# Synchronisation of the expert value sums in PSUM with the Vector engine's residual addition

A Trainium2 kernel in raw Bass, reviewed for correctness before it was run.

## The reference

~~~python
import jax, jax.numpy as jnp
from jax import lax
import numpy as np
D_MODEL = 1024
BATCH = 1
SEQ = 256
DEPTH = 2
N_META = 16
N_A_LAYERS = DEPTH // 2
N_B_LAYERS = DEPTH - N_A_LAYERS
N_HEADS = 8
HEAD_DIM = D_MODEL // N_HEADS
N_KV_HEADS = 2
GROUP = N_HEADS // N_KV_HEADS
ROPE_THETA = 500000.0
IDX_HEADS = 4
IDX_DIM = 64
INDEX_TOPK = 256
Q_BLOCK = 128
PEER_HEADS = 8
PEER_QUERY_DIM = 256
PEER_HALF = PEER_QUERY_DIM // 2
N_KEYS = 128
N_EXPERTS = N_KEYS * N_KEYS
PEER_TOPK = 16
PEER_CHUNK = 128
RMS_EPS = 1e-6
A_Q = N_HEADS * HEAD_DIM
A_K = N_KV_HEADS * HEAD_DIM
A_V = N_KV_HEADS * HEAD_DIM
A_QI = IDX_HEADS * IDX_DIM
A_KI = IDX_DIM
A_WI = IDX_HEADS
A_COLS = A_Q + A_K + A_V + A_QI + A_KI + A_WI
A_SPLITS = [A_Q, A_Q + A_K, A_Q + A_K + A_V, A_Q + A_K + A_V + A_QI, A_Q + A_K + A_V + A_QI + A_KI]
kernel_name = "yoco_dsa_stickbreak_peer_meta"
def rms_norm(x, gain):
    xf = x.astype(jnp.float32)
    y = xf * lax.rsqrt(jnp.mean(xf * xf, axis=-1, keepdims=True) + RMS_EPS)
    return (y * gain.astype(jnp.float32)).astype(x.dtype)
def partial_rope(x, pos):
    d = x.shape[-1]
    r = d // 4
    half = r // 2
    inv = ROPE_THETA ** (-jnp.arange(half, dtype=jnp.float32) * 2.0 / r)
    ang = pos[:, None] * inv[None, :]
    cos = jnp.cos(ang)[None, :, None, :]
    sin = jnp.sin(ang)[None, :, None, :]
    xf = x.astype(jnp.float32)
    x1 = xf[..., :half]
    x2 = xf[..., half:r]
    out = jnp.concatenate([x1 * cos - x2 * sin, x2 * cos + x1 * sin, xf[..., r:]], axis=-1)
    return out.astype(x.dtype)
def to_blocks(a):
    b, t = a.shape[:2]
    a = a.reshape((b, t // Q_BLOCK, Q_BLOCK) + a.shape[2:])
    return jnp.moveaxis(a, 1, 0)
def from_blocks(a):
    a = jnp.moveaxis(a, 0, 1)
    return a.reshape((a.shape[0], a.shape[1] * a.shape[2]) + a.shape[3:])
def dsa_attention(hn, w_in, q_gain, k_gain, w_o, pos, topk):
    b, t, _ = hn.shape
    proj = hn @ w_in
    q, k, v, qi, ki, wi = jnp.split(proj, A_SPLITS, axis=-1)
    q = partial_rope(rms_norm(q.reshape(b, t, N_HEADS, HEAD_DIM), q_gain), pos)
    k = partial_rope(rms_norm(k.reshape(b, t, N_KV_HEADS, HEAD_DIM), k_gain), pos)
    v = v.reshape(b, t, N_KV_HEADS, HEAD_DIM)
    qi = partial_rope(qi.reshape(b, t, IDX_HEADS, IDX_DIM), pos) * (IDX_DIM ** -0.5)
    ki = partial_rope(ki.reshape(b, t, 1, IDX_DIM), pos)[:, :, 0]
    wi = wi * (IDX_HEADS ** -0.5)
    key_pos = jnp.arange(t)
    gather = jax.vmap(lambda a, i: a[i])
    def block(args):
        qb, qib, wib, t0 = args
        qpos = t0 + jnp.arange(Q_BLOCK)
        causal = key_pos[None, :] <= qpos[:, None]
        score = jnp.einsum('bqhd,bsd->bqhs', qib.astype(jnp.float32), ki.astype(jnp.float32))
        score = jnp.einsum('bqhs,bqh->bqs', jax.nn.relu(score), wib.astype(jnp.float32))
        score = jnp.where(causal[None], score, -jnp.inf)
        _, sel = lax.top_k(score, topk)
        valid = sel <= qpos[None, :, None]
        k_sel = gather(k, sel)
        v_sel = gather(v, sel)
        qg = qb.reshape(b, Q_BLOCK, N_KV_HEADS, GROUP, HEAD_DIM)
        logits = jnp.einsum('bqhgd,bqnhd->bqhgn', qg, k_sel).astype(jnp.float32) * (HEAD_DIM ** -0.5)
        logits = jnp.where(valid[:, :, None, None, :], logits, -jnp.inf)
        p = jax.nn.softmax(logits, axis=-1).astype(v.dtype)
        o = jnp.einsum('bqhgn,bqnhd->bqhgd', p, v_sel)
        return o.reshape(b, Q_BLOCK, N_HEADS * HEAD_DIM)
    starts = jnp.arange(t // Q_BLOCK) * Q_BLOCK
    o = lax.map(block, (to_blocks(q), to_blocks(qi), to_blocks(wi), starts))
    return from_blocks(o) @ w_o
def stick_breaking_attention(hn, w_q, w_o, k, v):
    b, t, _ = hn.shape
    q = (hn @ w_q).reshape(b, t, N_KV_HEADS, GROUP, HEAD_DIM)
    key_pos = jnp.arange(t)
    def block(args):
        qb, t0 = args
        qpos = t0 + jnp.arange(Q_BLOCK)
        causal = key_pos[None, :] < qpos[:, None]
        z = jnp.einsum('bqhgd,bshd->bhgqs', qb, k).astype(jnp.float32) * (HEAD_DIM ** -0.5)
        log_keep = jnp.where(causal, jax.nn.log_sigmoid(-z), 0.0)
        between = lax.cumsum(log_keep, axis=4, reverse=True) - log_keep
        a = jnp.where(causal, jnp.exp(jax.nn.log_sigmoid(z) + between), 0.0).astype(v.dtype)
        o = jnp.einsum('bhgqs,bshd->bqhgd', a, v)
        return o.reshape(b, Q_BLOCK, N_HEADS * HEAD_DIM)
    starts = jnp.arange(t // Q_BLOCK) * Q_BLOCK
    o = lax.map(block, (to_blocks(q), starts))
    return from_blocks(o) @ w_o
def peer_ffn(hn, w_q, subkeys, u, v):
    b, t, d = hn.shape
    n = b * t
    xt = hn.reshape(n, d)
    q = (xt @ w_q).reshape(n, PEER_HEADS, 2, PEER_HALF)
    s = jnp.einsum('nhcd,ckd->nhck', q, subkeys).astype(jnp.float32)
    s_top, i_top = lax.top_k(s, PEER_TOPK)
    cand = s_top[:, :, 0, :, None] + s_top[:, :, 1, None, :]
    cand_id = i_top[:, :, 0, :, None] * N_KEYS + i_top[:, :, 1, None, :]
    best, pick = lax.top_k(cand.reshape(n, PEER_HEADS, PEER_TOPK * PEER_TOPK), PEER_TOPK)
    ids = jnp.take_along_axis(cand_id.reshape(n, PEER_HEADS, PEER_TOPK * PEER_TOPK), pick, axis=-1)
    g = jax.nn.softmax(best, axis=-1).astype(hn.dtype)
    n_chunks = n // PEER_CHUNK
    def chunk(args):
        xc, ic, gc = args
        u_sel = u[ic]
        v_sel = v[ic]
        act = jax.nn.gelu(jnp.einsum('cd,ced->ce', xc, u_sel), approximate=False) * gc
        return jnp.einsum('ce,ced->cd', act, v_sel)
    out = lax.map(chunk, (xt.reshape(n_chunks, PEER_CHUNK, d),
                          ids.reshape(n_chunks, PEER_CHUNK, PEER_HEADS * PEER_TOPK),
                          g.reshape(n_chunks, PEER_CHUNK, PEER_HEADS * PEER_TOPK)))
    return out.reshape(b, t, d)
def setup_inputs(seed: int = 0) -> dict:
    key = jax.random.key(seed)
    ks = jax.random.split(key, 20)
    f32 = jnp.float32
    hd = N_HEADS * HEAD_DIM
    def nrm(k, shape, scale):
        return jax.random.normal(k, shape, f32) * scale
    def gain(k, shape):
        return 1.0 + 0.02 * jax.random.normal(k, shape, f32)
    return {
        "x": nrm(ks[0], (BATCH, SEQ, D_MODEL), 1.0),
        "meta_tokens": nrm(ks[1], (N_META, D_MODEL), 1.0),
        "a_norm": gain(ks[2], (N_A_LAYERS, D_MODEL)),
        "a_w_in": nrm(ks[3], (N_A_LAYERS, D_MODEL, A_COLS), D_MODEL ** -0.5),
        "a_q_norm": gain(ks[4], (N_A_LAYERS, HEAD_DIM)),
        "a_k_norm": gain(ks[5], (N_A_LAYERS, HEAD_DIM)),
        "a_w_o": nrm(ks[6], (N_A_LAYERS, hd, D_MODEL), hd ** -0.5),
        "kv_norm": gain(ks[7], (D_MODEL,)),
        "kv_w": nrm(ks[8], (D_MODEL, 2 * N_KV_HEADS * HEAD_DIM), D_MODEL ** -0.5),
        "b_norm": gain(ks[9], (N_B_LAYERS, D_MODEL)),
        "b_w_q": nrm(ks[10], (N_B_LAYERS, D_MODEL, hd), D_MODEL ** -0.5),
        "b_w_o": nrm(ks[11], (N_B_LAYERS, hd, D_MODEL), hd ** -0.5),
        "ffn_norm": gain(ks[12], (DEPTH, D_MODEL)),
        "peer_w_q": nrm(ks[13], (DEPTH, D_MODEL, PEER_HEADS * PEER_QUERY_DIM), D_MODEL ** -0.5),
        "peer_subkeys": nrm(ks[14], (DEPTH, 2, N_KEYS, PEER_HALF), PEER_HALF ** -0.5),
        "peer_u": nrm(ks[15], (DEPTH, N_EXPERTS, D_MODEL), D_MODEL ** -0.5),
        "peer_v": nrm(ks[16], (DEPTH, N_EXPERTS, D_MODEL), 0.1),
    }
def reference(x, meta_tokens, a_norm, a_w_in, a_q_norm, a_k_norm, a_w_o, kv_norm, kv_w,
              b_norm, b_w_q, b_w_o, ffn_norm, peer_w_q, peer_subkeys, peer_u, peer_v):
    b, s, d = x.shape
    t = s + N_META
    t_pad = -(-t // Q_BLOCK) * Q_BLOCK
    h = jnp.concatenate([jnp.broadcast_to(meta_tokens[None].astype(x.dtype), (b, N_META, d)), x], axis=1)
    h = jnp.pad(h, ((0, 0), (0, t_pad - t), (0, 0)))
    pos = jnp.arange(t_pad, dtype=jnp.float32)
    topk = min(INDEX_TOPK, s // 4)
    shared_k = None
    shared_v = None
    for layer in range(DEPTH):
        if layer < N_A_LAYERS:
            h = h + dsa_attention(rms_norm(h, a_norm[layer]), a_w_in[layer], a_q_norm[layer],
                                  a_k_norm[layer], a_w_o[layer], pos, topk)
        else:
            j = layer - N_A_LAYERS
            h = h + stick_breaking_attention(rms_norm(h, b_norm[j]), b_w_q[j], b_w_o[j], shared_k, shared_v)
        h = h + peer_ffn(rms_norm(h, ffn_norm[layer]), peer_w_q[layer], peer_subkeys[layer],
                         peer_u[layer], peer_v[layer])
        if layer == N_A_LAYERS - 1:
            kv = (rms_norm(h, kv_norm) @ kv_w).reshape(b, t_pad, 2 * N_KV_HEADS, HEAD_DIM)
            shared_k, shared_v = jnp.split(kv, 2, axis=2)
    return h[:, N_META:N_META + s]
_drawn_inputs = setup_inputs
def setup_inputs(seed=0):
    import zlib
    import numpy as np
    out = dict(_drawn_inputs(seed))
    spreads = {}
    factors = {'a_q_norm': 8.0, 'a_k_norm': 8.0, 'kv_norm': 4.544, 'b_norm': 8.0, 'ffn_norm': 5.525}
    for name, (base, spread) in spreads.items():
        noise = np.random.default_rng([zlib.crc32(name.encode()), seed]).standard_normal(out[name].shape)
        drawn = base * np.exp(spread * noise) if base else spread * noise
        out[name] = __import__('jax').numpy.asarray(drawn.astype(out[name].dtype))
    for name, factor in factors.items():
        out[name] = (out[name] * factor).astype(out[name].dtype)
    return out
~~~

## The kernel before

This version failed with a data race:

~~~text
PsumBankConflict: PSUM bank conflict (core 0): DVE READ(banks) and the earlier PE WRITE(banks) both use PSUM bank 0, partitions 0-31, and nothing orders them: the earlier instruction is PE instruction #4114 and engine DVE is only synchronized with PE instructions through #4111. Two engines may not access one 2048-byte PSUM bank within the same 32-partition quadrant at the same time, reads included and whether or not their bytes overlap (here partitions 0-127 on PE and 0-127 on DVE): the bank is one single-ported RAM per partition and the hardware does not arbitrate. On trn2 the NEFF runs to completion and NRT reports TRAINIUM_NC_ERROR_TYPE_PSUM_COLLISION (NRT_EXEC_COMPLETED_WITH_ERR, code 1004), a colliding read can return corrupted data and a colliding Activation or DVE write is mostly dropped; measured for every pairing of a PE write, an Activation read or write and a DVE read or write in one block, clean across quadrants and across banks. Order the two with a semaphore wait, or put them on different banks. (neuron-cc's scheduler fences such pairs, in a pass concourse does not run; Tile serializes the accesses to each PSUM bank.)
Prior Instruction I-11029 :  PE Matmult out=[dt.float32@banks_set+288:[[4096, 128], [1, 144]]] in=[dt.float32@experts_set+34544:[[34816, 128], [1, 144]], dt.float32@ring_set+3074:[[6144, 128], [8, 128]]] start_tensor_calc=False stop_tensor_calc=True tile_size=(128, 128) tile_position=(0, 0) 
[cut]
~~~

Parts that the change does not touch are left out, as marked.

~~~python
from contextlib import ExitStack
import concourse.bass as bass
from concourse import mybir
F32 = mybir.dt.float32
U32 = mybir.dt.uint32
ALU = mybir.AluOpType
ACT = mybir.ActivationFunctionType
AX = mybir.AxisListType
P = 128
D = 1024
KC = D // P
META = 16
NT = [META, P, P]
OFF = [0, META, META + P]
T = META + 2 * P
KEYS = [META, META + P, T]
HEADS = 8
KV = 2
GROUP = HEADS // KV
IDX_HEADS = 4
TOPK = 64
Q_COLS = HEADS * 128
A_COLS = 1860
NKEYS = 128
SEL = 16
SCALE = 128.0 ** -0.5
IDX_SCALE = 1.0 / 16.0
EPS = 1e-6
NEG = -1.0e30
MASKED = -3.0e38
TAKEN = -3.4e38
TAKEN_BELOW = -3.2e38
SLOTS = 3
LIFTED = 3
DOTB = 4
GB = 3
HALF = NKEYS // 2
GT = 8
STREAM = ([("awo", s) for s in range(4)] + [("pq0", s) for s in range(8)] +
# ... lines 40 to 43 left out
FIRST = {}
for _n, (_k, _s) in enumerate(STREAM):
    FIRST.setdefault(_k, _n)
BY_DVE = ("u0", "u1")
PARTS = [4 if k in BY_DVE else 1 for k, _ in STREAM]
LANDED = [16 * sum(PARTS[m] for m in range(n % SLOTS, n + 1, SLOTS)) for n in range(len(STREAM))]
BY_PE = [sum(k not in BY_DVE for k, _ in STREAM[:n]) for n in range(len(STREAM) + 1)]
LIFTS = [2 * sum(k in BY_DVE for k, _ in STREAM[:n]) for n in range(len(STREAM) + 1)]
# ... lines 52 to 58 left out
def build(nc, x, meta, a_norm, a_w_in, a_q_norm, a_k_norm, a_w_o, kv_norm, kv_w, b_norm, b_w_q, b_w_o,
          ffn_norm, peer_w_q, peer_subkeys, peer_u, peer_v, rope, out):
    with ExitStack() as ctx:
        def sb(name, cols, dt=F32):
            return ctx.enter_context(nc.sbuf_tensor(name, [P, cols], dt))
        def sem(name):
            return ctx.enter_context(nc.semaphore(name))
        bank = ctx.enter_context(nc.psum_tensor("banks", [P, 8, 512], F32))
        big = sb("experts", NKEYS * T)
        M = big[:, :].rearrange("p (b t) -> p b t", t=T)
# ... lines 69 to 77 left out
        LW = lw_t[:, :].rearrange("p (s t k) -> p s t k", s=2, t=GT)
        rw_t = sb("one_hot_1", 2 * GT * HALF)
        RW = rw_t[:, :].rearrange("p (s t k) -> p s t k", s=2, t=GT)
        id_t = sb("ids_T", 3 * T)
        IDT = id_t[:, :].rearrange("p (m t) -> p m t", t=T)
# ... lines 83 to 92 left out
        PJ = [part(14880 + 1920 * i, 1920).rearrange("p (b d) -> p b d", d=P) for i in range(3)]
        TMP = part(20640, 1280)
        XN = part(21920, 3 * D).rearrange("p (i d) -> p i d", d=D)
        SQ = part(24992, KC * T).rearrange("p (c n) -> p c n", n=T)
        MS, RT, RS = (part(27168 + T * m, T) for m in range(3))
        V = part(27984, 3 * 256).rearrange("p (i d) -> p i d", d=256)
# ... lines 99 to 104 left out
        LATER = part(34432, T + 1)
        BIAS0 = part(34705, META)
        RO = part(22000, 3 * 48).rearrange("p (i c) -> p i c", c=48)
# ... lines 108 to 110 left out
        SCW = {1: (5120, 288), 2: (5408, 544)}
        BI = {1: (5952, 144), 2: (6096, 272)}
# ... lines 113 to 125 left out
        QT = part(0, 16 * T).rearrange("p (m t) -> p m t", t=T)
        QM = part(16 * T, 256).rearrange("p (k m) -> p k m", k=2)
        S0 = part(21760, 17 * 256).rearrange("p (r k) -> p r k", k=256)
        S1 = part(26112, 256)
        CAND = part(26368, 2048).rearrange("p (h n) -> p h n", n=256)
        CAND2 = part(28416, 256)
        TOP = part(28672, 256).rearrange("p (h n) -> p h n", n=32)
        TOPI = part(28928, 256).bitcast(U32).rearrange("p (h n) -> p h n", n=32)
        TOPF = part(29184, 256).rearrange("p (h n) -> p h n", n=32)
        BEST = part(29440, 128).rearrange("p (h n) -> p h n", n=SEL)
        PICK = part(29568, 128).bitcast(U32).rearrange("p (h n) -> p h n", n=SEL)
        PKA = part(29696, 256).bitcast(U32).rearrange("p (m h n) -> p m h n", m=2, n=SEL)
        PKF = part(29952, 256).rearrange("p (m h n) -> p m h n", m=2, n=SEL)
        OH = part(30208, 2048).rearrange("p (h k a) -> p h k a", k=SEL, a=SEL)
        IDF = part(32256, 384).rearrange("p (m n) -> p m n", n=P)
        GE = part(32640, 128).rearrange("p (h n) -> p h n", n=SEL)
        ZB = part(32768, 384).rearrange("p (m n) -> p m n", n=P)
        BD = part(33152, 128)
        XSEL = part(33280, META)
        GS = part(33296, 16)
        MI = part(33312, 48).rearrange("p (m n) -> p m n", n=SEL)
        OUT = part(0, 2 * D).rearrange("p (i d) -> p i d", d=D)
        qg, kg = part(22144, P), part(22272, P)
        WI = part(22400, 12).rearrange("p (i h) -> p i h", i=3)
# ... lines 150 to 219 left out
        s_gm = sem("s_gm")
        s_v = sem("s_v")
        s_ot = sem("s_ot")
        s_fina = sem("s_fina")
# ... lines 224 to 227 left out
        TURN = {1: 1, 0: 2, 2: 3}
        PJN = {1: 1, 2: 2, 0: 3}
        UNIT = {(0, 1, 0): 0, (0, 1, 1): 1, (0, 0, 0): 2, (0, 0, 1): 3, (0, 2, 0): 4, (0, 2, 1): 5,
                (1, 1, 0): 6, (1, 1, 1): 7, (1, 2, 0): 8, (1, 2, 1): 9}
        PTD = {(0, 1, 0): 1, (0, 1, 1): 2, (0, 2, 0): 3, (0, 2, 1): 4,
               (1, 1, 0): 5, (1, 1, 1): 6, (1, 2, 0): 7, (1, 2, 1): 8}
        LOW = [0, 0, 0, META]
        MSB = [0, 0, 7, 0]
        GAIN = {"a": 0, "kv": 1, "b": 2, "f0": 3, "f1": 4}
        OUTS = [[("a", xT, 0)], [("f0", xT, 0)], [("kv", xT2, 0), ("b", xT, META)], [("f1", xT, META)]]
        XTC = [0, 8, 16, 32, 40]
        GROUPS = [list(range(2, 18)) + [0, 1] + list(range(18, 34)), list(range(2, 34))]
        NG = [len(g) for g in GROUPS]
        ROUTED = [3, 5]
        SCORES = [9, 17]
        IDS = {(0, 1): 1, (0, 0): 2, (0, 2): 3, (1, 1): 4, (1, 2): 5}
        EXP_AFTER = [{1: 23, 0: 27, 2: 55}, {1: 23, 2: 51}]
        IDS_AFTER = [{1: 27, 0: 31, 2: 59}, {1: 27, 2: 55}]
# ... lines 246 to 331 left out
        def _(pool):
# ... lines 333 to 372 left out
            one_hots(0, 1)
            pool.wait_ge(s_v, 8)
            mask()
            one_hots(1, 0)
            one_hots(1, 1)
        @block.scalar
        def _(act):
            c = Chain(act, s_actc)
            A = act.activation
# ... lines 382 to 534 left out
        def _(dve):
# ... lines 536 to 602 left out
                    return
                b = 2 if i == 1 else 6
                dve.tensor_copy(kT[:, :, o:o + n], bank[:, b, 0:256].rearrange("p (h n) -> p h n", n=n))
                dve.tensor_copy(qiT[i][:, :, :], bank[:, b, 256:512].rearrange("p (h n) -> p h n", n=n))
                dve.tensor_copy(kiT[:, o:o + n], bank[:, b + 1, 0:n]).then_inc(s_qkd, 1)
            def later(i, strict):
                a = P + META - OFF[i] + strict
                return LATER[:NT[i], a:a + KEYS[i]]
            def select(i):
                keys = KEYS[i]
                r4 = heads_at(R0[i], i)
                sc, wk = (part(SCW[i][0] + keys * m, keys) for m in range(2))
                bias = part(*BI[i])
                dve.wait_ge(s_relu, i)
                dve.wait_ge(s_later, 1)
                c.do(ts(sc, r4[:, 0, :], WI[:, i, 0:1], None, ALU.mult))
                for h in range(1, IDX_HEADS):
                    c.do(stt(sc, r4[:, h, :], WI[:, i, h:h + 1], sc, ALU.mult, ALU.add))
                c.do(tt(sc, sc, later(i, 0), ALU.min))
                for r in range(TOPK // 8):
                    src, dst = (sc, wk) if r % 2 == 0 else (wk, sc)
                    c.do(dve.max(m8, src))
                    c.do(dve.match_replace(dst, m8, src, TAKEN))
                c.do(ts(bias, dst, TAKEN_BELOW, NEG, ALU.is_gt, ALU.mult))
                c.do(tt(bias, bias, later(i, 0), ALU.min))
            def soft_a(l, i, g):
                n, keys, u = NT[i], KEYS[i], UNIT[l, i, g]
                z = logits_at(l, i, g)[:n]
                dve.wait_ge(s_logit, u + 1)
                if l == 0:
                    r = 12 * u
                    bias = part(*BI[i])[:n, :] if i else BIAS0[:n, :]
                    stt(z, logit_banks(l, i, g), SCALE, bias.unsqueeze(1).broadcast_to([n, GROUP, keys]),
                        ALU.mult, ALU.add).then_inc(s_zread, 1)
                    dve.wait_ge(s_zread, u + 1)
                    c.do(dve.reduce_max(red[:n, r:r + 4], z, AX.X))
                    tt(z, z, red[:n, r:r + 4].unsqueeze(2).broadcast_to([n, GROUP, keys]), ALU.subtract).then_inc(s_e1, 1)
                else:
                    ts(z, logit_banks(l, i, g), SCALE, None, ALU.mult).then_inc(s_zread, 1)
                    dve.wait_ge(s_zread, u + 1)
                    stt(heads_at(E1[i, g], i), z, -1.0, z, ALU.mult, ALU.max).then_inc(s_e1, 1)
            def soft_b(l, i, g):
                n, keys, u = NT[i], KEYS[i], UNIT[l, i, g]
                z = logits_at(l, i, g)[:n]
                dve.wait_ge(s_e2, u + 1)
                if l == 0:
                    r = 12 * u
                    c.do(dve.reduce_sum(red[:n, r + 4:r + 8], z, AX.X))
                    c.do(dve.reciprocal(red[:n, r + 8:r + 12], red[:n, r + 4:r + 8]))
                    tt(z, z, red[:n, r + 8:r + 12].unsqueeze(2).broadcast_to([n, GROUP, keys]), ALU.mult).then_inc(s_prob, 1)
                    return
                e, cs = heads_at(E1[i, g], i), heads_at(C1[i, g], i)
                c.do(stt(e, z, 0.0, e, ALU.max, ALU.add))
                later_keys = later(i, 1).unsqueeze(1).broadcast_to([n, GROUP, keys])
                c.do(stt(e, later_keys, 0.0, e, ALU.is_gt, ALU.mult))
                for h in range(GROUP):
                    ins = dve.tensor_tensor_scan(cs[:, h, :][:, ::-1], one[:, :].broadcast_to([n, keys]),
                                                 e[:, h, :][:, ::-1], 0.0, ALU.mult, ALU.add)
                c.do(ins)
                c.do(tt(z, z, cs, ALU.subtract))
                tt(z, z, later_keys, ALU.min).then_inc(s_e3, 1)
            def turned(l, i, g):
                n = NT[i]
                dve.wait_ge(s_PTp, UNIT[l, i, g] + 1)
                for j in range(i):
                    ins = dve.tensor_copy(weights_at(l, i, g)[:NT[j], j, :], turn_out(i, g, j, NT[j]))
                ins.then_inc(s_PTd, 1)
            def res(l):
                lo = META * l
                for m in range(KC):
                    dve.wait_ge(s_wo, 8 * l + m + 1)
                    tt(hT[:, m, lo:], hT[:, m, lo:], bank[:, m, :T - lo], ALU.add).then_inc(s_ht, 1)
            def queries(l):
                lo = META * l
                for m in range(1, 16, 2):
                    dve.wait_ge(s_pq, 16 * l + m + 1)
                    dve.tensor_copy(QT[:, m, lo:], bank[:, m % 8, :T - lo]).then_inc(s_qtd, 1)
            def lift(l, b):
                gb, n = NKEYS * l + b, FIRST[("u0", "u1")[l]] + b // 2
                dve.wait_ge(s_slot[n % SLOTS], LANDED[n])
                if gb >= LIFTED:
                    dve.wait_ge(s_dot, gb - LIFTED + 1)
                dve.transpose(lifted[:, gb % LIFTED, :].rearrange("p (c r i) -> p c r i", c=KC, r=4),
                              ring[:, n % SLOTS, D * (b % 2):D * (b % 2) + D].rearrange("p (r j c) -> p c r j", r=4, c=KC)).then_inc(s_lift, 1)
            def best_keys(l, i, h):
                row, at = {0: 16, 1: h, 2: 8 + h}[i], SCORES[l - 1] if l else 0
                dve.wait_ge(s_sc, at + (row // 2 + 1 if i else 9))
                for k in range(2):
                    ins = dve.max(TOP[:, h, 16 * k:16 * k + 8], S0[:, row, P * k:P * k + P])
                c.do(ins)
                for k in range(2):
                    top = TOP[:, h, 16 * k:16 * k + 8]
                    dve.max_index(TOPI[:, h, 16 * k:16 * k + 8], top, S0[:, row, P * k:P * k + P])
                    ins = dve.match_replace(S1[:, P * k:P * k + P], top, S0[:, row, P * k:P * k + P], TAKEN)
                c.do(ins)
                for k in range(2):
                    ins = dve.max(TOP[:, h, 16 * k + 8:16 * k + 16], S1[:, P * k:P * k + P])
                c.do(ins)
                for k in range(2):
                    dve.max_index(TOPI[:, h, 16 * k + 8:16 * k + 16], TOP[:, h, 16 * k + 8:16 * k + 16], S1[:, P * k:P * k + P])
            def candidates(n):
                a = TOP[:, 0:n, 0:16].unsqueeze(3).broadcast_to([P, n, SEL, SEL])
                b = TOP[:, 0:n, 16:32].unsqueeze(2).broadcast_to([P, n, SEL, SEL])
                c.do(tt(CAND[:, 0:n, :].rearrange("p h (a b) -> p h a b", a=SEL), a, b, ALU.add))
            def best_pairs(h):
                c.do(dve.max(BEST[:, h, 0:8], CAND[:, h, :]))
                dve.max_index(PICK[:, h, 0:8], BEST[:, h, 0:8], CAND[:, h, :])
                c.do(dve.match_replace(CAND2, BEST[:, h, 0:8], CAND[:, h, :], TAKEN))
                c.do(dve.max(BEST[:, h, 8:16], CAND2))
                dve.max_index(PICK[:, h, 8:16], BEST[:, h, 8:16], CAND2)
            def decode(l, i):
                n, no = HEADS if i else 1, IDS[l, i]
                tt(GE[:, 0:n, :], BEST[:, 0:n, :], BEST[:, 0:n, 0:1].broadcast_to([P, n, SEL]), ALU.subtract).then_inc(s_ge, 1)
                dve.wait_ge(s_ge, no)
                ts(PKA[:, 0, 0:n, :], PICK[:, 0:n, :], 4, None, ALU.logical_shift_right)
                ts(PKA[:, 1, 0:n, :], PICK[:, 0:n, :], 15, None, ALU.bitwise_and)
                c.do(dve.tensor_copy(TOPF[:, 0:n, :], TOPI[:, 0:n, :]))
                c.do(dve.tensor_copy(PKF[:, :, 0:n, :], PKA[:, :, 0:n, :]))
                found = IDF if i else MI
                if i and no > 1:
                    dve.wait_ge(s_idp, no - 1)
                for m in range(2):
                    c.do(tt(OH[:, 0:n], PKF[:, m, 0:n, :].unsqueeze(3).broadcast_to([P, n, SEL, SEL]),
                            iota[:, 0:SEL].unsqueeze(1).unsqueeze(1).broadcast_to([P, n, SEL, SEL]), ALU.is_equal))
                    c.do(tt(OH[:, 0:n], OH[:, 0:n],
                            TOPF[:, 0:n, 16 * m:16 * m + 16].unsqueeze(2).broadcast_to([P, n, SEL, SEL]), ALU.mult))
                    c.do(dve.reduce_sum(found[:, m, :].rearrange("p (h k) -> p h k", k=SEL), OH[:, 0:n], AX.X))
                dve.wait_ge(s_gexp, no)
                c.do(dve.reduce_sum(GS[:, 0:n], GE[:, 0:n, :], AX.X))
                c.do(dve.reciprocal(GS[:, 8:8 + n], GS[:, 0:n]))
                ins = tt(found[:, 2, :].rearrange("p (h k) -> p h k", k=SEL), GE[:, 0:n, :],
                         GS[:, 8:8 + n].unsqueeze(2).broadcast_to([P, n, SEL]), ALU.mult)
                if i:
                    ins.then_inc(s_dec, 1)
                    return
                c.do(ins)
                dve.wait_ge(s_rows, 1)
                for m in range(3):
                    ins = tt(ZB[:, m, :].rearrange("p (h k) -> p h k", k=SEL), MI[:, m, :].unsqueeze(1).broadcast_to([P, HEADS, SEL]),
                             BD.rearrange("p (h k) -> p h k", k=SEL), ALU.mult)
                ins.then_inc(s_dec, 1)
            def one_hot(l, hf, n):
                gg, q = group_no(l, hf, n), GROUPS[l][n]
                dve.wait_ge(s_idT, ids_ready(l, q))
                if gg >= 2:
                    dve.wait_ge(s_g, gg - 1)
                tt(RW[:, gg % 2], iota[:, HALF * hf:HALF * hf + HALF].unsqueeze(1).broadcast_to([P, GT, HALF]),
                   IDT[:, 0, GT * q:GT * q + GT].unsqueeze(2).broadcast_to([P, GT, HALF]), ALU.is_equal).then_inc(s_R, 1)
            def gate(l, hf, n):
                gg, q = group_no(l, hf, n), GROUPS[l][n]
                dve.wait_ge(s_g, gg + 1)
                dve.wait_ge(s_h, NKEYS * l + HALF * (hf + 1))
                m = M[:, HALF * hf:HALF * hf + HALF, GT * q:GT * q + GT]
                tt(m, m, gate_out(gg), ALU.mult).then_inc(s_gm, 1)
            def route(l, i, b):
                if i == 0:
                    best_keys(l, 0, 0)
                    candidates(1)
                    best_pairs(0)
                    decode(l, 0)
                    for _ in range(4):
                        lift(l, b)
                        b += 1
                    return b
                for h in range(HEADS):
                    best_keys(l, i, h)
                    lift(l, b)
                    lift(l, b + 1)
                    b += 2
                candidates(HEADS)
                for h in range(HEADS):
                    best_pairs(h)
                    lift(l, b)
                    b += 1
                decode(l, i)
                for _ in range(4):
                    lift(l, b)
                    b += 1
                return b
            def experts(l):
                b = 0
                for i in (1, 0, 2) if l == 0 else (1, 2):
                    b = route(l, i, b)
                for b in range(b, HALF):
                    lift(l, b)
                one_hot(l, 0, 0)
                for b in range(HALF, NKEYS):
                    lift(l, b)
                    for n in turns(b - 1 - HALF, NG[l]) if b > HALF else ():
                        if n:
                            gate(l, 0, n - 1)
                        if n + 1 < NG[l]:
                            one_hot(l, 0, n + 1)
                gate(l, 0, NG[l] - 1)
                one_hot(l, 1, 0)
                one_hot(l, 1, 1)
                for n in range(NG[l]):
                    gate(l, 1, n)
                    if n + 2 < NG[l]:
                        one_hot(l, 1, n + 2)
                for m in range(KC):
                    dve.wait_ge(s_v, 8 * l + m + 1)
                    for a, z, b in v_out(l, m):
                        ins = tt(hT[:, m, a:z], hT[:, m, a:z], b, ALU.add)
                    ins.then_inc(s_ht, 1)
            dve.wait_ge(s_tr, 1)
            dve.tensor_copy(skT[:, :, :], bank[:, 1, :].rearrange("p (m k) -> p m k", k=P)).then_inc(s_setup, 1)
            dve.wait_ge(s_const, 1)
            for m in range(KC):
                dve.wait_ge(s_xt, m + 1)
                dve.tensor_copy(hT[:, m, :], bank[:, m, :T]).then_inc(s_ht, 1)
            norm(0)
            dve.wait_ge(s_rope, 64)
            project(1)
            project(2)
            qk(1)
            project(0)
            qk(0)
            k_out(1)
            k_out(0)
            qk(2)
            select(1)
            k_out(2)
            for g in range(2):
                soft_a(0, 1, g)
            for g in range(2):
                soft_b(0, 1, g)
            for g in range(2):
                soft_a(0, 0, g)
                turned(0, 1, g)
            for g in range(2):
                soft_b(0, 0, g)
            select(2)
            for g in range(2):
                soft_a(0, 2, g)
            for g in range(2):
                soft_b(0, 2, g)
            for g in range(2):
                turned(0, 2, g)
            res(0)
            norm(1)
            queries(0)
            experts(0)
            norm(2)
            dve.wait_ge(s_kv, 1)
            for i in range(3):
                ins = dve.tensor_copy(V[:NT[i], i, :], bank[:NT[i], 2 + i, 0:256])
            ins.then_inc(s_kvd, 1)
            dve.wait_ge(s_later, 2)
            soft_a(1, 1, 0)
            soft_a(1, 1, 1)
            soft_a(1, 2, 0)
            for g in range(2):
                soft_b(1, 1, g)
            for g in range(2):
                turned(1, 1, g)
            soft_a(1, 2, 1)
            for g in range(2):
                soft_b(1, 2, g)
            for g in range(2):
                turned(1, 2, g)
            res(1)
            norm(3)
            queries(1)
            experts(1)
            for i in (1, 2):
                dve.wait_ge(s_ot, 2 * i)
                dve.tensor_copy(halves(i, 1), out_bank(i, 1)).then_inc(s_find, 1)
        @block.tensor
        def _(pe):
            mm = pe.matmul
            def put(dst, src):
                n = src.shape[0]
                return pe.transpose(dst, src, ident[:n, :n])
            def landed(kind, s):
                n = FIRST[kind] + s
                pe.wait_ge(s_slot[n % SLOTS], LANDED[n])
                return ring[:, n % SLOTS, :]
            def means(k):
                lo = LOW[k]
                for m in range(KC):
                    pe.wait_ge(s_sq, 8 * k + m + 1)
                    ins = mm(bank[:, MSB[k], :T - lo], one[:, :].broadcast_to([P, P]), SQ[:, m, lo:],
                             start=m == 0, stop=m == KC - 1)
                ins.then_inc(s_ms, 1)
            def project(m, i):
                n, o, b = NT[i], OFF[i], 0 if i == 1 else 4
                for k, (a, z) in enumerate(((0, 512), (512, 1024), (1024, 1536), (1536, A_COLS) if i else (1792, 1856))):
                    ins = mm(bank[:n, b + k, :z - a], xT[:, m, o:o + n], w_in[:, m, a:z], start=m == 0, stop=m == KC - 1)
                if m == KC - 1:
                    ins.then_inc(s_proj, 1)
            def qk_t(i):
                n, pj = NT[i], PJ[i]
                pe.wait_ge(s_roped, TURN[i])
                if i == 2:
                    pe.wait_ge(s_qk, TURN[0])
                    pe.wait_ge(s_qkd, TURN[0])
                b = 0 if i == 1 else 4
                for k, h in enumerate((0, 1, 2, 3, 4, 5, 6, 7, 8, 9, 12, 13, 14) if i else (0, 1, 2, 3, 4, 5, 6, 7, 8, 9, 14)):
                    a = n * k if i or k < 8 else 512 + n * (k - 8)
                    ins = put(bank[:, b + a // 512, a % 512:a % 512 + n], pj[:n, h, :])
                ins.then_inc(s_qkT, 1)
            def index(i):
                pe.wait_ge(s_qk, TURN[i])
                pe.wait_ge(s_qkd, TURN[2 if i == 2 else 0])
                for h in range(IDX_HEADS):
                    r = slice(64 * (h % 2), 64 * (h % 2) + 64)
                    ins = mm(bank[:, 4 * (i - 1) + h, :KEYS[i]], qiT[i][r, h // 2, :], kiT[r, :KEYS[i]], start=True, stop=True)
                ins.then_inc(s_idx, 1)
            def logits(l, i, g):
                n, o = NT[i], OFF[i]
                for h in range(GROUP):
                    ins = mm(logit_banks(l, i, g)[:, h, :], qT[:, GROUP * g + h, o:o + n], kT[:, g, :KEYS[i]], start=True, stop=True)
                ins.then_inc(s_logit, 1)
            def turn(l, i, g):
                n, u = NT[i], UNIT[l, i, g]
                if l == 0:
                    pe.wait_ge(s_prob, u + 1)
                else:
                    pe.wait_ge(s_probb, u - 5)
                for j in range(i + 1):
                    to = turn_out(i, g, j, NT[j])
                    for h in range(GROUP):
                        ins = put(to[:, n * h:n * h + n], logits_at(l, i, g)[:n, h, OFF[j]:OFF[j] + NT[j]])
                ins.then_inc(s_PTp, 1)
            def pv(l, i, g):
                u = UNIT[l, i, g]
                pe.wait_ge(s_PT, u + 1)
                if i:
                    pe.wait_ge(s_PTd, PTD[l, i, g])
                for j in range(i + 1):
                    kn = NT[j]
                    ins = mm(pv_out(i, g), V[:kn, j, P * g:P * g + P], weights_at(l, i, g)[:kn, j, :], start=j == 0, stop=j == i)
                ins.then_inc(s_pv, 1)
            def wo(l):
                lo = META * l
                pe.wait_ge(s_oT, 10 if l else 6)
                for s in range(4):
                    w = landed(("awo", "bwo")[l], s).rearrange("p (h n) -> p h n", h=2)
                    for h in (2 * s, 2 * s + 1):
                        for m in range(KC):
                            ins = mm(bank[:, m, :T - lo], perm(w[:, h % 2, :], m), oT[:, h, lo:], start=h == 0, stop=h == HEADS - 1)
                            if h == HEADS - 1:
                                ins.then_inc(s_wo, 1)
                    if s < 3:
                        ins.then_inc(s_used, 1)
                pe.wait_ge(s_wo, 8 * l + 8)
                pe.sem_inc(s_used, 1)
            def queries(l):
                lo = META * l
                for hf in range(2):
                    for s in range(4):
                        w = landed(("pq0", "pq1")[l], 4 * hf + s).rearrange("p (c n) -> p c n", c=2)
                        for m in (2 * s, 2 * s + 1):
                            pe.wait_ge(s_xT, XTC[3 * l + 1] + m + 1)
                            for k in range(8):
                                if hf and m == 0:
                                    if k % 2 == 0:
                                        pe.wait_ge(s_qta, 8 * l + k // 2 + 1)
                                    else:
                                        pe.wait_ge(s_qtd, 8 * l + k // 2 + 1)
                                ins = mm(bank[:, k, :T - lo], w[:, m % 2, P * k:P * k + P], xT[:, m, lo:],
                                         start=m == 0, stop=m == KC - 1)
                                if m == KC - 1:
                                    ins.then_inc(s_pq, 1)
                        if s < 3:
                            ins.then_inc(s_used, 1)
                    pe.wait_ge(s_pq, 16 * l + 8 * hf + 8)
                    pe.sem_inc(s_used, 1)
            def scores(l):
                pe.wait_ge(s_qta, 8 * l + 8)
                pe.wait_ge(s_qtd, 8 * l + 8)
                for i in (1, 2):
                    for h in range(HEADS):
                        for k in range(2):
                            a = 256 * (h % 2) + P * k
                            ins = mm(bank[:, 4 * (i - 1) + h // 2, a:a + P], QT[:, 2 * h + k, OFF[i]:OFF[i] + P], skT[:, 2 * l + k, :],
                                     start=True, stop=True)
                        if h % 2:
                            ins.then_inc(s_score, 1)
                if l == 0:
                    pe.wait_ge(s_sc, 1)
                    pe.wait_ge(s_qm, 1)
                    for k in range(2):
                        ins = mm(bank[:, 0, P * k:P * k + P], QM[:, k, :], skT[:, k, :], start=True, stop=True)
                    ins.then_inc(s_score, 1)
            def group(l, hf, n):
                gg = group_no(l, hf, n)
                pe.wait_ge(s_L, gg + 1)
                pe.wait_ge(s_R, gg + 1)
                if gg >= GB:
                    pe.wait_ge(s_gm, gg - GB + 1)
                for t in range(GT):
                    ins = mm(gate_out(gg)[:, :, t], LW[:, gg % 2, t, :], RW[:, gg % 2, t, :], start=True, stop=True)
                ins.then_inc(s_g, 1)
            def ids(l, i):
                n = NT[i]
                pe.wait_ge(s_dec, IDS[l, i])
                if IDS[l, i] > 1:
                    pe.wait_ge(s_idT, IDS[l, i] - 1)
                for m in range(3):
                    to = bank[:, 4, n * m:n * m + n]
# ... lines 1005 to 1027 left out
            def values(l):
# ... lines 1029 to 1032 left out
                for b in range(NKEYS):
# ... lines 1034 to 1037 left out
                    for m in range(KC):
                        for a, z, to in v_out(l, m):
                            ins = mm(to, perm(w[:, b % 2, :], m), M[:, b, a:z], start=False, stop=b == NKEYS - 1, skip_group_check=True)
                        if b == NKEYS - 1:
                            ins.then_inc(s_v, 1)
                    if b % 2 and b < NKEYS - 1:
                        ins.then_inc(s_used, 1)
                    if b < HALF:
                        for n in turns(b, NG[l]):
                            group(l, 1, n)
                pe.wait_ge(s_v, 8 * l + 8)
                pe.sem_inc(s_used, 1)
            pe.wait_ge(s_const, 1)
# ... lines 1051 to 1159 left out
_INS = ["x", "meta_tokens", "a_norm", "a_w_in", "a_q_norm", "a_k_norm", "a_w_o", "kv_norm", "kv_w", "b_norm",
# ... lines 1161 to 1170 left out
def kernel(**inputs):
# ... lines 1172 to 1177 left out
    for name in _INS + ["rope"]:
        a = _rope_table() if name == "rope" else _np.ascontiguousarray(inputs[name])
        arrays[f"in_{name}_dram"] = a
        args.append(nc.dram_tensor(f"in_{name}_dram", a.shape, _mybir.dt.from_np(a.dtype), kind="ExternalInput").ap())
    args.append(nc.dram_tensor("out_0_dram", (1, 2 * P, D), F32, kind="ExternalOutput").ap())
# ... lines 1183 to 1186 left out
~~~

## The change

At the end of each PEER layer, the tensor engine accumulates the expert value product over 128 key blocks into PSUM, with the eight 128-row output blocks packed several to a bank. The Vector engine then adds those sums to the residual stream `hT`. The edit makes the Vector engine wait once for all eight blocks of the layer before its first PSUM read, so that no packed bank is read while the tensor engine is still writing it. The per-block `s_ht` increments stay, so the next norm can still follow block by block.

~~~diff
--- before.py
+++ after.py
@@ -799,10 +799,10 @@
                 for n in range(NG[l]):
                     gate(l, 1, n)
                     if n + 2 < NG[l]:
                         one_hot(l, 1, n + 2)
+                dve.wait_ge(s_v, 8 * l + 8)
                 for m in range(KC):
-                    dve.wait_ge(s_v, 8 * l + m + 1)
                     for a, z, b in v_out(l, m):
                         ins = tt(hT[:, m, a:z], hT[:, m, a:z], b, ALU.add)
                     ins.then_inc(s_ht, 1)
             dve.wait_ge(s_tr, 1)
~~~

## The check

The check is the build for the chip, then a run in the instruction-level simulator with its race detector on. The run must end, and the outputs must be finite and agree with the reference within bounds. The ways it can end:

A. it passes
B. a data race: two accesses to the same memory (SBUF, PSUM or DRAM) that nothing orders, a PSUM bank conflict among them
C. a semaphore race: a wait that different increments can meet, or an increment or clear that is not ordered with a wait and can change what the wait sees
D. deadlock or hang: instructions wait on each other for ever, whether the build finds the cycle, the simulator stops, or the run times out
E. NaN or inf turns up in an output or on the way
F. wrong values: finite, but they differ from the reference by more than the check allows
G. a read of memory that was never written or still holds another tile's data, or an access out of bounds
H. the build refuses the kernel: no space, an operand or instruction that the hardware rules do not allow, or a check of the builder such as low-precision accumulation
I. the chip stops the program with an error

## The review, before the run

**The reported collision.** The earlier PE write reads `experts+34544`, which is 127·272, so b = 127. Its stationary operand is `ring+3074` = 2048 + 1024 + 2, so slot 1, odd b, m = 2. It writes bank 0 at columns 288 to 431.

A span of 144 columns at offset 288 means that m = 0, 1 and 2 share bank 0. The old `dve.wait_ge(s_v, 8 * l + m + 1)` released the read of block m while blocks m+1 and m+2 were still being written to the same bank. "Only synchronized through #4111" fits: m = 0 ends at #4111, and m = 2 starts at #4114. The Trainium skill's page on PSUM says that two engines may not touch one bank and quadrant at once, even at disjoint columns.

**Does the new wait cover every write?** `if b == NKEYS - 1: ins.then_inc(s_v, 1)` fires once per m, on the last chunk of that m. That is 8 increments per layer, reaching 8 and then 16. `dve.wait_ge(s_v, 8 * l + 8)` is met only by the m = 7 increment of that layer. The skill's TensorE page states that matmuls complete in program order, so every earlier write is covered. Both chunks of every m, and every bank of `v_out`, are now ordered before the first DVE read.

**Deadlock.** Within b = 127 the shown m loop contains no wait, so PE needs nothing from DVE between its first and eighth `s_v` increments. PE's own `pe.wait_ge(s_v, 8 * l + 8)` needs only PE. All gates are issued on DVE before the new wait, so PE cannot be starved of `s_gm`. Safe.

**Semaphore meaning.** Only PE increments `s_v` in the shown code. Pool's `pool.wait_ge(s_v, 8)` still sees the same counts. `s_ht` still gets 8 increments per call. Safe.

**PE writes that follow while DVE still reads.** After layer 0, ACT can square block 0 as soon as its `s_ht` arrives, and `means(2)` can then start. It writes `MSB[2]` = 7. Eight 144-column chunks at three per bank and eight 128-column chunks at four per bank need five banks. `GB = 3` leaves three for the gates, so bank 7 should lie outside `v_out`. The kv matmuls need the whole normalised row, hence all eight `s_ht`. Safe on that inferred layout.

**SBUF reuse.** `SQ` and `MS` to `RS` occupy columns 24992 to 27983 of `big`, which are M rows 91 to 102. PE has finished these by the time any `s_ht` of this phase fires, and the later wait only strengthens that order. `LATER` starts at 34432 and overlaps M rows 126 and 127; Pool's `mask()` waits for `s_v` 8.

**Sibling readers.** `res` reads one bank per m, and `wo` finishes its last write to that bank before the matching `s_wo`. `queries` also uses one bank per k and guards the second pass with `s_qta` and `s_qtd`. Neither repeats the packing fault.

**Gates.** `group` waits `s_gm >= gg - GB + 1` for its three banks. `one_hot` waits `s_g >= gg - 1` for its two `RW` slots. The counts agree.

**Numerics.** The additions are unchanged. Every value matmul has `start=False`, so the result rests on the clearing step at the head of `values`, which is cut. Per-chunk starts would have erased their neighbours' bits, so avoiding them is the right scheme. The earlier run stopped before any output was compared.

**Least trusted place.** It is the unseen tail after `experts(1)`. PE transposes `hT` into `out_bank`, possibly after only some of the `s_ht` increments, while DVE may still be reading `v_out(1, m)`. If `out_bank(1, 0)` shares a bank with blocks 4 to 7, the same kind of collision returns. No shown line closes this. The deliberate choice of bank 7 in `MSB` suggests that the author tracked such overlaps.

Chances: A 0.67, B 0.14, C 0.02, D 0.03, E 0.02, F 0.09, G 0.02, H 0.01, I 0.00.

Forecast: A.

## The result

The version deadlocked.

~~~text
DeadlockException: Deadlock detected!
simulate(): machine quiescent with 64 timeline(s) still parked — deadlock:
  core 0 I-11346: parked on DeviceAcquire { device: Engine { engine: PE, component: WAIT_STAGE }, role: OTHER, parts: DeviceParts { mask: 65535, mode: 0 } }
  core 0 I-11346: parked on SemWait { wait: SyncWait { sync_type: semaphore, id: 123, ant_name: Some("s_xT"), wait_mode: sem_ge_imm, wait_value: Some(41), wait_reg: None }, receive_overhead_ns: 29 }
  core 0 I-11347: parked on DeviceAcquire { device: Engine { engine: PE, component: WAIT_STAGE }, role: OTHER, parts: DeviceParts { mask: 65535, mode: 0 } }
  core 0 I-11348: parked on DeviceAcquire { device: Engine { engine: PE, component: WAIT_STAGE }, role: OTHER, parts: DeviceParts { mask: 65535, mode: 0 } }
  core 0 I-11349: parked on DeviceAcquire { device: Engine { engine: PE, component: WAIT_STAGE }, role: OTHER, parts: DeviceParts { mask: 65535, mode: 0 } }
  core 0 I-11350: parked on DeviceAcquire { device: Engine { engine: PE, component: WAIT_STAGE }, role: OTHER, parts: DeviceParts { mask: 65535, mode: 0 } }
  core 0 I-11351: parked on DeviceAcquire { device: Engine { engine: PE, component: WAIT_STAGE }, role: OTHER, parts: DeviceParts { mask: 65535, mode: 0 } }
  core 0 I-11352: parked on DeviceAcquire { device: Engine { engine: PE, component: WAIT_STAGE }, role: OTHER, parts: DeviceParts { mask: 65535, mode: 0 } }
  core 0 I-11353: parked on DeviceAcquire { device: Engine { engine: PE, component: WAIT_STAGE }, role: OTHER, parts: DeviceParts { mask: 65535, mode: 0 } }
  core 0 I-11355: parked on DeviceAcquire { device: Engine { engine: PE, component: ISSUE_QUEUE }, role: OTHER, parts: DeviceParts { mask: 65535, mode: 0 } }
  core 0 I-1775: parked on SemWait { wait: SyncWait { sync_type: semaphore, id: 163, ant_name: Some("s_idT"), wait_mode: sem_ge_imm, wait_value: Some(4), wait_reg: None }, receive_overhead_ns: 8 }
  core 0 I-2917: parked on SemWait { wait: SyncWait { sync_type: semaphore, id: 153, ant_name: Some("s_pq"), wait_mode: sem_ge_imm, wait_value: Some(17), wait_reg: None }, receive_overhead_ns: 8 }
  core 0 I-2919: parked on DeviceAcquire { device: Engine { engine: Activation, component: WAIT_STAGE }, role: OTHER, parts: DeviceParts { mask: 65535, mode: 0 } }
  core 0 I-2921: parked on DeviceAcquire { device: Engine { engine: Activation, component: WAIT_STAGE }, role: OTHER, parts: DeviceParts { mask: 65535, mode: 0 } }
  core 0 I-2923: parked on DeviceAcquire { device: Engine { engine: Activation, component: WAIT_STAGE }, role: OTHER, parts: DeviceParts { mask: 65535, mode: 0 } }
[cut]
~~~

## The repair

A later version passed the same check. Against the failing version:

~~~diff
--- before.py
+++ after.py
@@ -229,19 +229,19 @@
         PJN = {1: 1, 2: 2, 0: 3}
         UNIT = {(0, 1, 0): 0, (0, 1, 1): 1, (0, 0, 0): 2, (0, 0, 1): 3, (0, 2, 0): 4, (0, 2, 1): 5,
                 (1, 1, 0): 6, (1, 1, 1): 7, (1, 2, 0): 8, (1, 2, 1): 9}
         PTD = {(0, 1, 0): 1, (0, 1, 1): 2, (0, 2, 0): 3, (0, 2, 1): 4,
                (1, 1, 0): 5, (1, 1, 1): 6, (1, 2, 0): 7, (1, 2, 1): 8}
         LOW = [0, 0, 0, META]
         MSB = [0, 0, 7, 0]
         GAIN = {"a": 0, "kv": 1, "b": 2, "f0": 3, "f1": 4}
         OUTS = [[("a", xT, 0)], [("f0", xT, 0)], [("kv", xT2, 0), ("b", xT, META)], [("f1", xT, META)]]
-        XTC = [0, 8, 16, 32, 40]
+        XTC = [0, 8, 16, 32]
         GROUPS = [list(range(2, 18)) + [0, 1] + list(range(18, 34)), list(range(2, 34))]
         NG = [len(g) for g in GROUPS]
         ROUTED = [3, 5]
         SCORES = [9, 17]
         IDS = {(0, 1): 1, (0, 0): 2, (0, 2): 3, (1, 1): 4, (1, 2): 5}
         EXP_AFTER = [{1: 23, 0: 27, 2: 55}, {1: 23, 2: 51}]
         IDS_AFTER = [{1: 27, 0: 31, 2: 59}, {1: 27, 2: 55}]
         def group_no(l, hf, n):
             return 2 * NG[0] * l + NG[l] * hf + n
@@ -948,19 +948,19 @@
                         ins.then_inc(s_used, 1)
                 pe.wait_ge(s_wo, 8 * l + 8)
                 pe.sem_inc(s_used, 1)
             def queries(l):
                 lo = META * l
                 for hf in range(2):
                     for s in range(4):
                         w = landed(("pq0", "pq1")[l], 4 * hf + s).rearrange("p (c n) -> p c n", c=2)
                         for m in (2 * s, 2 * s + 1):
-                            pe.wait_ge(s_xT, XTC[3 * l + 1] + m + 1)
+                            pe.wait_ge(s_xT, XTC[2 * l + 1] + m + 1)
                             for k in range(8):
                                 if hf and m == 0:
                                     if k % 2 == 0:
                                         pe.wait_ge(s_qta, 8 * l + k // 2 + 1)
                                     else:
                                         pe.wait_ge(s_qtd, 8 * l + k // 2 + 1)
                                 ins = mm(bank[:, k, :T - lo], w[:, m % 2, P * k:P * k + P], xT[:, m, lo:],
                                          start=m == 0, stop=m == KC - 1)
                                 if m == KC - 1:
~~~

## Which parts matter

Each of these was run through the same check:

- only the part of the repair at lines 238 to 238 (from `XTC = [0, 8, 16, 32, 40]`) of the failing version: was refused by the build ("IndexError: list index out of range /   line 1183, in kernel: build(nc, *args) /   line 871, in build: @block.tensor")
- only the part of the repair at lines 957 to 957 (from `pe.wait_ge(s_xT, XTC[3 * l + 1] + m + 1)`) of the failing version: passed the check

## Why

**The fault.** It lies in the tensor engine's `queries`, outside the changed lines:

`pe.wait_ge(s_xT, XTC[3 * l + 1] + m + 1)`

`XTC = [0, 8, 16, 32, 40]` is a running count of `s_xT`, with one start per norm and the total at the end. `OUTS` lists four norms with 1, 1, 2 and 1 outputs. At `KC` = 8 blocks per output they add 8, 8, 16 and 8. So norm 0 covers counts 1 to 8, norm 1 (`f0`) 9 to 16, norm 2 (`kv` and `b`) 17 to 32, and norm 3 (`f1`) 33 to 40. The last entry, 40, is the end of all norms and not the start of one.

For l = 0 the index is 1 and the base is 8. The waits are for 9 to 16, which is `f0`, as wanted. For l = 1 the index is 4 and the base is 40. The first wait asks for 40 + 0 + 1 = 41, while `f1` ends at 40. The tool shows exactly this wait: `s_xT` with `wait_value: Some(41)`.

**Who waits for whom.** The DVE code issues `norm(3)` and then `queries(1)`. In PE's `queries(1)` the `s_xT` wait stands in front of every matmul. The `s_pq` increments come only at `m == KC - 1`, after it.

There is no cycle at the root. PE waits for a 41st increment that nothing makes. The other engines then wait for PE:

- I-2917 is parked on `s_pq` at 17; the output does not name its engine, but the entries listed after it are Activation's. That is 16·1 + 1, the first increment of layer 1, which PE would give in the pass it never started.
- I-1775 waits for `s_idT` at 4, the number `IDS` gives to `(1, 1)`. The id transposes of layer 1 wait for `s_dec`, which follows routing, scores and these queries. The output does not name the engine of I-1775.

**Relation to the change.** The edit did not create this wait. The old run was stopped by a bank conflict whose 144-column write at offset 288 fits layer 0: its M operand starts at column 0 of a row (34544 = 127·272), while `GROUPS[1]` leaves out the first 16 columns (an inference, since `v_out` is left out). Once `dve.wait_ge(s_v, 8 * l + 8)` orders those reads, execution gets as far as layer 1 and meets the fault. The repair leaves the edit in place.

**The repair.** Changing the index to `XTC[2 * l + 1]` gives entries 1 and 3, that is bases 8 and 32. Layer 1 then waits for 33 to 40, one count per block of `f1`. This line alone passed the check. It is a real cure: each wait now names the block that the matmul reads, and no wait was dropped.

Removing the entry 40 has no part in the cure. Alone it was refused with "IndexError: list index out of range", at line 871 in `build`, because index 4 no longer exists. With the other line in place the entry is not needed, since the full repair also passed.

**Not settled.** The code that increments `s_xT` is left out. The eight per output is read from the steps of `XTC` and agrees with both runs: 41 was never reached, and waits up to 40 were met.

## On a chip

It would hang on a chip too: PE would wait for a semaphore value that no instruction produces, and the other engines would stop behind it. This rests on the counts in the code and on the Trainium skill's page "Debugging Trainium Hangs", which names an unsatisfiable semaphore wait as a cause of kernel hangs; no chip run is shown.

## The review in hindsight

The review forecast A and gave deadlock 0.03. Its deadlock paragraph covered only the edited wait and the `s_v` and `s_gm` waits beside it: "Within b = 127 the shown m loop contains no wait, so PE needs nothing from DVE between its first and eighth `s_v` increments." That is sound, but it closes only that one place.

The miss is in the sibling check: "`queries` also uses one bank per k and guards the second pass with `s_qta` and `s_qtd`." It looked at `queries` for bank packing alone and passed over the `s_xT` wait just above those two. It took for granted that this wait could be met in layer 1.

Enough was printed to find the wait, although the code that increments `s_xT` was not. `OUTS` sums to 5 outputs, and at 8 blocks each, as the steps of `XTC` show, the counter ends at 40. `XTC[3 * l + 1]` at l = 1 is `XTC[4]` = 40, so the first wait is 41. The layer-0 value, 8, is right, which makes the expression look plausible until l = 1 is put in.

The review also noted that "The earlier run stopped before any output was compared", but did not draw the further point. If that stop was in layer 0, the run shown had not reached the waits of `queries(1)`. Its analysis of the bank conflict and of the new wait holds, since the repair keeps that wait.

## What to carry to other kernels

When a change clears a failure that stopped the run early, the code after that point has not been exercised yet; count its semaphore waits as if they were new. Evaluate each wait expression at every value of its loop or layer variable, the last one above all, and compare it with the total number of increments. In a table of running counts, tell the entries that are starts from a final entry that is the grand total: a wait for more than the total can never be met by those increments.
